# A change to a kernel

A Trainium2 kernel in raw Bass. Each change is traced through the code before it is run; then its result is given, and at the end why.

## The inputs

From the reference program:

~~~python
D_MODEL = 1024
BATCH = 1
SEQ = 256
DEPTH = 2
CHUNK = 64
N_A = DEPTH // 2
N_B = DEPTH - N_A
RET_HEADS = 4
RET_DK = D_MODEL // RET_HEADS
RET_DV = 2 * RET_DK
RET_V = RET_HEADS * RET_DV
MLA_HEADS = 8
QK_NOPE = 128
QK_ROPE = 64
V_HEAD = 128
Q_LORA = 256
KV_LORA = 128
Q_BLOCK = 128
N_EXPERTS = 16
N_GROUPS = 4
EXPERTS_PER_GROUP = N_EXPERTS // N_GROUPS
TOP_K = 2
D_EXPERT = 512
ROPE_THETA = 10000.0
EPS = 1e-6
kernel_name = "yoco_retention_mla_grouped_moe"
_drawn_inputs = setup_inputs
def setup_inputs(seed: int = 0) -> dict:
    key = jax.random.key(seed)
    ks = jax.random.split(key, 32)
    f32 = jnp.float32
    D = D_MODEL
    def nrm(k, shape, fan_in, mult=1.0):
        return jax.random.normal(k, shape, f32) * (mult * fan_in ** -0.5)
    def gain(k, shape):
        return 1.0 + 0.02 * jax.random.normal(k, shape, f32)
    offset = jax.random.randint(ks[2], (BATCH, 1), 0, 4096, dtype=jnp.int32)
    positions = offset + jnp.arange(SEQ, dtype=jnp.int32)[None, :]
    return {
        "x": jax.random.normal(ks[0], (BATCH, SEQ, D), f32),
        "c": jax.random.normal(ks[1], (BATCH, D), f32),
        "positions": positions,
        "w_mod": nrm(ks[3], (DEPTH, D, 6 * D), D, 0.5),
        "b_mod": 0.02 * jax.random.normal(ks[4], (DEPTH, 6 * D), f32),
        "norm_mix": gain(ks[5], (DEPTH, D)),
        "norm_ffn": gain(ks[6], (DEPTH, D)),
        "ret_w_in": nrm(ks[7], (N_A, D, 2 * D + 2 * RET_V), D),
        "ret_w_out": nrm(ks[8], (N_A, RET_V, D), RET_V),
        "w_mod_kv": nrm(ks[9], (D, 2 * D), D, 0.5),
        "b_mod_kv": 0.02 * jax.random.normal(ks[10], (2 * D,), f32),
        "norm_kv": gain(ks[11], (D,)),
        "mla_w_kv_a": nrm(ks[12], (D, KV_LORA + QK_ROPE), D),
        "mla_kv_norm": gain(ks[13], (KV_LORA,)),
        "mla_w_kv_b": nrm(ks[14], (KV_LORA, MLA_HEADS * (QK_NOPE + V_HEAD)), KV_LORA),
        "mla_w_q_a": nrm(ks[15], (N_B, D, Q_LORA), D),
        "mla_q_norm": gain(ks[16], (N_B, Q_LORA)),
        "mla_w_q_b": nrm(ks[17], (N_B, Q_LORA, MLA_HEADS * (QK_NOPE + QK_ROPE)), Q_LORA),
        "mla_w_o": nrm(ks[18], (N_B, MLA_HEADS * V_HEAD, D), MLA_HEADS * V_HEAD),
        "router_w": nrm(ks[19], (D, N_EXPERTS), D),
        "router_b": 0.01 * jax.random.normal(ks[20], (N_EXPERTS,), f32),
        "moe_w_gate": nrm(ks[21], (DEPTH, N_EXPERTS, D, D_EXPERT), D),
        "moe_w_up": nrm(ks[22], (DEPTH, N_EXPERTS, D, D_EXPERT), D),
        "moe_w_down": nrm(ks[23], (DEPTH, N_EXPERTS, D_EXPERT, D), D_EXPERT),
        "final_norm": gain(ks[24], (D,)),
    }
def setup_inputs(seed=0):
    import zlib
    import numpy as np
    out = dict(_drawn_inputs(seed))
    spreads = {}
    factors = {'b_mod_kv': 4.69,
     'norm_kv': 8.0,
     'mla_kv_norm': 8.0,
     'mla_q_norm': 8.0,
     'final_norm': 2.86}
    for name, (base, spread) in spreads.items():
        noise = np.random.default_rng([zlib.crc32(name.encode()), seed]).standard_normal(out[name].shape)
        drawn = base * np.exp(spread * noise) if base else spread * noise
        out[name] = __import__('jax').numpy.asarray(drawn.astype(out[name].dtype))
    for name, factor in factors.items():
        out[name] = (out[name] * factor).astype(out[name].dtype)
    return out
~~~

## The kernel

This version passes the check below. Parts that the changes do not touch are left out, as marked.

~~~python
from contextlib import ExitStack
import numpy as np
import concourse.bass as bass
from concourse import mybir
F32 = mybir.dt.float32
I32 = mybir.dt.int32
ALU = mybir.AluOpType
ACT = mybir.ActivationFunctionType
AX = mybir.AxisListType
P = 128
D = 1024
KT = D // P
# ... lines 13 to 16 left out
MH, NOPE, ROPE, VH = 8, 128, 64, 128
HALF = ROPE // 2
QL, KVL = 256, 128
NE, NG, EG = 16, 4, 4
DE = 512
PAIRS = NE // 2
SLOTS = 64
ROUNDS = SEQ // SLOTS
CH = 64
SOFT = float(NOPE + ROPE) ** -0.5
RING = 6
C_IDENT = 0
C_TRI = C_IDENT + P
C_ONES = C_TRI + P
# ... lines 31 to 33 left out
C_ROW = C_SUM4 + NE
# ... lines 35 to 40 left out
C_ALL = C_DECAY + RH * SEQ
# ... lines 42 to 64 left out
MODV = [(0, 0), (0, 1), (0, 2), (0, 3), (0, 4), (0, 5), (2, 0), (2, 1)] + [(1, i) for i in range(6)]
FIRST_MOD = 4
# ... lines 67 to 74 stand in the diff
        FOLDED[(_v, _half)] = len(FOLDED) + 1
MOD_STORED = {}
for _v, _w in enumerate(MODV):
# ... lines 78 to 89 stand in the diff
    ROUND_MODS.append(list(range(_m, _m + MODS_PER_ROUND[_r])))
    _m += len(ROUND_MODS[-1])
    if _r >= EARLY:
        STREAM.append(("win", _r))
    if _r > EARLY:
# ... lines 95 to 111 stand in the diff
            return ctx.enter_context(nc.sbuf_tensor(name, shape, dt))
        def sem(name):
            return ctx.enter_context(nc.semaphore(name))
# ... lines 115 to 119 left out
        gate = sb("gate", [P, 4, D])
        part = sb("part", [P, 2, D])
        cst = sb("cst", [P, C_ALL])
        rows, late = acc[0:N_ROWS, 0, :], acc[0:N_LATE, 1, :]
        gains = sb("gains", [3, P])
        cols = sb("cols", [P, KT, N_ROWS])
        cols_n = sb("cols_n", [P, KT, N_ROWS])
        gcol = sb("gcol", [P, KT, N_LATE])
        gcol_n = sb("gcol_n", [P, KT, N_LATE])
        ffn_n = sb("ffn_n", [P, 2, 2, KT])
        ffn_scale = sb("ffn_scale", [P, KT])
        wrm = sb("wrm", [P, KT, 32])
        shifted = sb("shifted", [P, NE])
        fixed = sb("fixed", [P, NE])
        logit = sb("logit", [P, TT, NE])
        eps = sb("eps", [P, 1])
        lat_gain = sb("lat_gain", [P, 3])
# ... lines 137 to 142 stand in the diff
        msq, var, root, rstd = stat[:, 0:4], stat[:, 4:8], stat[:, 8:12], stat[:, 12:16]
# ... lines 144 to 147 left out
        cmp1 = sb("cmp1", [P, TT * NG * EG * EG])
# ... lines 149 to 159 left out
        row_id = sb("row_id", [P, 1], I32)
# ... lines 161 to 169 left out
        at = [0]
# ... lines 171 to 184 left out
        prod = take(1024).rearrange("p (f s) -> p f s", f=2)
        at[0] = spare
# ... lines 187 to 193 stand in the diff
        def yT(k):
# ... lines 195 to 198 left out
        at[0] = kept
# ... lines 200 to 209 left out
        at[0] = kept
        hnT = take(2048).rearrange("p (k s) -> p k s", s=SEQ)
        oT = hnT
# ... lines 213 to 227 left out
        bank = [ctx.enter_context(nc.psum_tensor(f"bank{i}", [P, 512], F32)) for i in range(8)]
        mla_bank = bank[4:] + bank[:4]
        att_bank = [mla_bank[7], mla_bank[0], mla_bank[5]]
        ident = cst[:, C_IDENT:C_IDENT + P]
        tri = cst[:, C_TRI:C_TRI + P]
        ones = cst[:, C_ONES:C_ONES + P]
        slots0 = cst[:, C_SLOT:C_SLOT + SLOTS]
        outs = [nc.dram_tensor(f"outs{l}", (2 * SEQ, D), F32, kind="Internal").ap() for l in range(2)]
        def tok(tt):
            return slice(tt * P, (tt + 1) * P)
# ... lines 238 to 241 left out
        landed = [[sem(f"landed{f}_{i}") for i in range(RING)] for f in range(2)]
# ... lines 243 to 245 left out
        x_in = [sem(f"x_in{i}") for i in range(TT)]
        small_in, pos_in, cst_in, decay_in, gb_in, fn_in, router_in = (
            sem(n) for n in ("small_in", "pos_in", "cst_in", "decay_in", "gb_in", "fn_in", "router_in"))
        raw_dve, raw_act = sem("raw_dve"), sem("raw_act")
        rows_turned, cols_copied, c_silu = (sem(n) for n in ("rows_turned", "cols_copied", "c_silu"))
        angles_ready, trig_ready = sem("angles_ready"), sem("trig_ready")
# ... lines 252 to 259 stand in the diff
            sem(n) for n in ("win_done", "rope_mult", "rope_done", "v_copied", "g_silu"))
        ret_scores, inner_ready, o_done, o_var, o_root, o_norm, yh_ready, yh_turned, yT_copied = (
            sem(n) for n in ("ret_scores", "inner_ready", "o_done", "o_var", "o_root", "o_norm",
                             "yh_ready", "yh_turned", "yT_copied"))
        mix_done, h_prod, h_ready = sem("mix_done"), sem("h_prod"), sem("h_ready")
        h_turned, ht_act, ht_dve, prep_ready, fixed_done, fixed_copied = (
# ... lines 266 to 277 left out
        kv_done, kv_act, kv_dve, qb_done, qb_act, qb_dve, kr_mult, kr_ready, qr_mult, qr_ready = (
            sem(n) for n in ("kv_done", "kv_act", "kv_dve", "qb_done", "qb_act", "qb_dve", "kr_mult",
                             "kr_ready", "qr_mult", "qr_ready"))
# ... lines 281 to 287 left out
        S = {n: sem(n) for n in MOE}
# ... lines 289 to 293 left out
            def step(self, eng, ins):
                self.n += 1
                ins.then_inc(self.s, 1)
                eng.wait_ge(self.s, self.n)
        block = ctx.enter_context(nc.Block())
        @block.sync
        def _(sp):
            def source(kind, n):
                if kind == "mod":
                    m, b = MODV[n // 2]
                    w = t["w_mod_kv"] if m == 2 else t["w_mod"][m]
                    if n < FIRST_MOD:
                        c = (1 - n % 2) * D + (n // 2) * 512
                        return w[:, c:c + 512].rearrange("(p k) n -> p k n", p=P)
                    return w[:, b * D:(b + 1) * D].rearrange("(p k) n -> p k n", p=P)[:, 4 * (n % 2):4 * (n % 2) + 4, :]
                if kind == "win":
                    b = WIN[n]
                    return t["ret_w_in"][0, :, b * 512:(b + 1) * 512].rearrange("(k p) n -> p k n", p=P)
                if kind == "wout":
                    return t["ret_w_out"][0, n * 512:(n + 1) * 512, :].rearrange("(p k) n -> p k n", p=P)
                if kind == "kva":
                    return t["mla_w_kv_a"].rearrange("(p k) n -> p k n", p=P)
                if kind == "qa":
                    return t["mla_w_q_a"][0].rearrange("(p k) n -> p k n", p=P)
                if kind == "kvb":
                    return t["mla_w_kv_b"].rearrange("(k p) n -> p k n", p=P)
                if kind == "qb":
                    return t["mla_w_q_b"][0].rearrange("(k p) n -> p k n", p=P)
                n = int(kind[2])
                return t["mla_w_o"][0, n * 512:(n + 1) * 512, :].rearrange("(k p) n -> p k n", p=P)
            def load(i, src, halves=(0, 1)):
                if len(src.shape) == 4:
                    dst = slot(i).rearrange("p (a k n) -> p a k n", a=2, k=2)
                    for f in halves:
                        sp.dma_start(dst[:, f], src[:, f]).then_inc(landed[f][i % RING], 16)
                    return
                k, n = src.shape[1], src.shape[2]
                dst = slot(i)[:, 0:k * n].rearrange("p (k n) -> p k n", k=k)
                for f in halves:
                    ks, ns = slice(0, k), slice(f * n // 2, (f + 1) * n // 2)
                    if k > 1:
                        ks, ns = slice(f * k // 2, (f + 1) * k // 2), slice(0, n)
                    sp.dma_start(dst[:, ks, ns], src[:, ks, ns]).then_inc(landed[f][i % RING], 16)
            def matrix(l, pair, j):
                w = t[("moe_w_gate", "moe_w_up", "moe_w_down")[j // 2]][l]
                w = w[bass.ds(pair * 2 + j % 2, 1)]
                if j < 4:
# ... lines 341 to 347 stand in the diff
                if (kind, n) == ("wout", 3):
                    s, v = mix_done, 4
                sp.wait_ge(s, v)
# ... lines 351 to 370 left out
            for l in range(2):
# ... lines 372 to 400 left out
                def freed(j, begun):
                    if j == 0:
                        sp.wait_ge(S["gate_done"], begun)
                    if j == 2:
                        sp.wait_ge(S["up_done"], begun * 2)
                    if j == 4:
                        sp.wait_ge(S["down_done"], begun * 2)
# ... lines 408 to 438 left out
                for f in range(2):
                    for j in range(4, 6):
                        load(base + 14 + j, matrix(l, 3, j), (f,))
                with sp.Fori(4, PAIRS) as pair:
                    begun = sp.value_load(bounds[l][0:1, bass.ds(pair, 1)], min_val=1, max_val=ROUNDS * PAIRS * (l + 1))
# ... lines 444 to 452 stand in the diff
            sp.wait_ge(stored, 16 * TT)
        @block.tensor
        def _(pe):
# ... lines 456 to 459 left out
            def keep_warm(n, b):
                for _ in range(n):
                    pe.matmul(bank[b][:], ones, cst[:, 0:512], start=True, stop=True)
# ... lines 463 to 494 left out
            def mod_fold(m):
                pe.wait_ge(mod_sum, m + 1)
                v, f = divmod(m, 2)
                for j in range(4):
# ... lines 499 to 524 stand in the diff
                for k in range(KT):
# ... lines 526 to 572 left out
            for r in range(EARLY, 12):
# ... lines 574 to 598 left out
                if r >= 4 and r % 2 == 0:
# ... lines 600 to 609 left out
                                        start=(f == 0), stop=(f == 1))
# ... lines 611 to 616 stand in the diff
                    pe.wait_ge(g_silu, 2 * hd + 2)
# ... lines 618 to 623 left out
            def wout(i, tt):
# ... lines 625 to 638 left out
            pe.wait_ge(o_norm, 8)
# ... lines 640 to 667 stand in the diff
                n = 1 + 2 * l
                def turn_h(tt, f):
                    for j in range(4):
                        k = 4 * f + j
                        at = bank[(5, 6, 7, 4)[2 * tt + f]][:, j * P:(j + 1) * P]
                        if tt == 1 and f == 1 and j >= 2:
                            at = bank[6][:, (j - 2) * P:(j - 1) * P]
# ... lines 675 to 700 left out
                for tt in range(TT):
# ... lines 702 to 708 stand in the diff
                ins.then_inc(counted, 1)
                pe.matmul(bank[4][:, 0:TT * NE], tri, chosen[:].rearrange("p t e -> p (t e)"), start=True, stop=False)
                pe.matmul(bank[4][:, NE:2 * NE], ones, chosen[:, 0, :], start=False, stop=True).then_inc(ranked, 1)
                keep_warm(1, 5)
# ... lines 713 to 718 stand in the diff
                    chosen_slots = pick_last if last else pick
                    with pe.Fori(begin, end) as u:
                        pe.wait_ge(S["picked"], u + pair + (PAIRS - 1) * l + (0 if last else 1))
# ... lines 722 to 840 left out
            def item(name, k):
# ... lines 842 to 844 left out
            kva = item("kva", 0)[:, 0:KT * 192].rearrange("p (k n) -> p k n", k=KT)
            pe.wait_ge(xn_dve, 8)
            pe.wait_ge(xn_act, 8)
            for tt in range(TT):
                for k in range(KT):
# ... lines 850 to 856 stand in the diff
                    ins = pe.matmul(mla_bank[5][:, f * SEQ:(f + 1) * SEQ], kr_w[:, f, k, :], hnT[:, k, :],
                                    start=(k == 0), stop=(k == KT - 1))
            ins.then_inc(kr_raw, 1)
            qa = item("qa", 0)[:, 0:KT * QL].rearrange("p (k n) -> p k n", k=KT)
            pe.wait_ge(xn_dve, 12)
            pe.wait_ge(xn_act, 12)
            for tt in range(TT):
                for k in range(KT):
# ... lines 865 to 872 stand in the diff
            pe.wait_ge(lat_norm, 4)
            for j in range(2):
                for tt in range(TT):
                    ins = pe.transpose(mla_bank[0][:, (2 * j + tt) * P:(2 * j + tt + 1) * P], qn[:, tt, j * P:(j + 1) * P], ident)
            ins.then_inc(lat_turned, 1)
# ... lines 878 to 883 stand in the diff
            pe.wait_ge(kr_mult, 2)
# ... lines 885 to 890 left out
            qb = item("qb", 0)[:, 0:2 * 1536].rearrange("p (k h n) -> p k h n", k=2, h=MH)
# ... lines 892 to 931 left out
            def attend(hd):
# ... lines 933 to 937 left out
# ... lines 938 to 943 stand in the diff
# ... lines 944 to 955 left out
            for i in range(2):
                w = item(f"wo{i}", 0).rearrange("p (k n) -> p k n", k=4)
# ... lines 958 to 970 stand in the diff
            A = act.activation
            act.dma_start(cst[:, 0:C_DECAY], t["constants"][:, 0:C_DECAY]).then_inc(cst_in, 16)
            act.dma_start(rows[13:15, :], t["norm_mix"]).then_inc(small_in, 16)
            act.dma_start(posi, t["positions"].to_broadcast([P, SEQ])).then_inc(pos_in, 16)
# ... lines 975 to 999 left out
            def modulate(n, dst, which, shift):
                for b in (1, 3):
                    act.wait_ge(y_turned, 2 * n + b + 1)
                    for f in range(2):
                        k = 2 * b + f
                        A(dst[:, k, :], bank[4 + b][:, f * SEQ:(f + 1) * SEQ], ACT.Identity,
                          bias=modc[:, shift + k:shift + k + 1],
# ... lines 1007 to 1009 left out
            A(cpad[:, :, 0], cols[:, :, 0], ACT.Silu).then_inc(c_silu, 1)
            squares_of(0)
            def copy_head(hd, g):
                act.wait_ge(yh_turned, 2 * hd + g + 1)
# ... lines 1014 to 1019 stand in the diff
# ... lines 1020 to 1032 left out
            for r in range(12):
# ... lines 1034 to 1050 left out
                    copy_head(hd - 1, 1)
# ... lines 1052 to 1061 stand in the diff
                    act.wait_ge(rt_sq, 3 * l + sq)
                    A(root[:, tt:tt + 1], msq[:, sq - 1:sq], ACT.Sqrt, bias=bias, scale=1.0 / D).then_inc(rt_root, 1)
                def copy_turned(b, q):
                    act.wait_ge(h_turned, 4 * l + q + 1)
                    A(xnT[:, 4 * (q % 2):4 * (q % 2) + 4, tok(q // 2)], bank[b][:].rearrange("p (k s) -> p k s", k=4), ACT.Copy).then_inc(ht_act, 1)
# ... lines 1067 to 1075 stand in the diff
                copy_turned(6, 1)
                act.wait_ge(h_ready, 4 * l + 4)
                A(y[:, 1, 512:1024], h[:, 1, 512:1024], ACT.Square, accum_out=msq[:, 2:3]).then_inc(rt_sq, 1)
# ... lines 1079 to 1113 left out
            act.dma_start(gate[:, 0, :], t["final_norm"].unsqueeze(0).to_broadcast([P, D])).then_inc(fn_in, 16)
# ... lines 1115 to 1122 stand in the diff
            for tt in range(TT):
                act.wait_ge(qa_raw, 1)
                A(qn[:, tt, :], mla_bank[6][:, tt * QL:(tt + 1) * QL], ACT.Square, accum_out=msq[:, 2 + tt:3 + tt]).then_inc(lat_sq, 1)
            act.wait_ge(lat_ms, 2)
            A(root[:, 0:4], var[:, 0:4], ACT.Sqrt).then_inc(lat_root, 1)
# ... lines 1128 to 1152 left out
            def head_out(hd):
                act.wait_ge(att_o, hd + 1)
                A(oT[:, hd, :], mla_bank[3 + hd % 2][:, 0:SEQ], ACT.Copy).then_inc(oT_ready, 1)
            head_exp(0)
            for hd in range(MH):
                if hd + 1 < MH:
                    head_exp(hd + 1)
                head_turned(hd)
# ... lines 1161 to 1166 stand in the diff
        def _(dve):
# ... lines 1168 to 1204 left out
            def scales(which, scol, gain):
                scale_steps.step(dve, dve.scalar_tensor_tensor(scale[:, which, :], modc[:, scol:scol + 8], 1.0,
                                                               gain, ALU.add, ALU.mult))
# ... lines 1208 to 1245 left out
            dve.wait_ge(angles_ready, 1)
# ... lines 1247 to 1262 stand in the diff
                    else:
# ... lines 1264 to 1278 stand in the diff
                    if MODV[v - 1] in GATES:
                        gate_store(v - 1, 1)
                elif MODV[v] in GATES:
                    gate_store(v, 0)
# ... lines 1283 to 1300 left out
            for r in range(12):
# ... lines 1302 to 1324 left out
                if r >= 4 and r % 2 == 1:
# ... lines 1326 to 1337 left out
                    for tt in range(TT):
# ... lines 1339 to 1374 stand in the diff
                    s = slice(n * 512, (n + 1) * 512)
                    dve.wait_ge(mix_done, 4 * l + i + 1)
                    dve.tensor_tensor(acc[:, tt, s], bank[banks[i]][:], gate[:, 2 * l, s], ALU.mult).then_inc(h_prod, 1)
                for i in range(3):
                    weighted(i)
                dve.wait_ge(rt_root, 2 * l + 1)
                dve.reciprocal(rstd[:, 0:1], root[:, 0:1]).then_inc(rstd_ready, 1)
                dve.wait_ge(rt_sq, 3 * l + 2)
                dve.tensor_scalar(msq[:, 3:4], msq[:, 1:2], 1.0 / D, EPS, ALU.mult, ALU.add).then_inc(rstd_ready, 1)
                weighted(3)
                dve.wait_ge(h_prod, 4 * l + 4)
                s = slice(512, 1024)
                dve.tensor_tensor(h[:, 1, s], h[:, 1, s], acc[:, 1, s], ALU.add).then_inc(h_ready, 1)
            def experts(l):
# ... lines 1389 to 1450 left out
                dve.tensor_tensor(pick.rearrange("p t (e s) -> p t e s", e=2), slots0.unsqueeze(1).unsqueeze(1).to_broadcast(four),
                                  place[:, :, 0:2].unsqueeze(3).to_broadcast(four), ALU.is_equal).then_inc(S["picked"], 1)
# ... lines 1453 to 1456 left out
                own.step(dve, dve.scalar_tensor_tensor(two_last[:, 1], rank_last, 0.5, chosen_last, ALU.is_gt, ALU.mult))
# ... lines 1458 to 1463 stand in the diff
                    dve.sem_inc(S["h_added"], 1)
# ... lines 1465 to 1502 left out
                if l == 0:
                    own.step(dve, dve.tensor_copy(boundf[:, 0:1], boundf[:, PAIRS:PAIRS + 1]))
# ... lines 1505 to 1518 stand in the diff
            dve.wait_ge(lat_root, 1)
            own.step(dve, dve.reciprocal(rstd[:, 0:4], root[:, 0:4]))
            for tt in range(TT):
                dve.tensor_scalar(cn[:, tt, :], mla_bank[4][:, tt * KVL:(tt + 1) * KVL], rstd[:, tt:tt + 1], None, ALU.mult).then_inc(lat_norm, 1)
            for tt in range(TT):
                dve.tensor_scalar(qn[:, tt, :], mla_bank[6][:, tt * QL:(tt + 1) * QL], rstd[:, 2 + tt:3 + tt], None, ALU.mult).then_inc(lat_norm, 1)
# ... lines 1525 to 1536 stand in the diff
                for i in range(2):
# ... lines 1538 to 1543 stand in the diff
            def head_max(hd):
# ... lines 1545 to 1564 left out
            for hd in range(MH):
# ... lines 1566 to 1572 stand in the diff
                inverse_rms(4, tt)
                dve.scalar_tensor_tensor(acc[:, tt, :], h[:, tt, :], rstd[:, tt:tt + 1], gate[:, 0, :],
                                         ALU.mult, ALU.mult).then_inc(h_ready, 1)
        @block.gpsimd
        def _(pool):
# ... lines 1578 to 1597 left out
            def experts(l):
# ... lines 1599 to 1607 left out
                def scatter(src, ids, landed):
                    pool.indirect_dma_start(out=outs[l], out_offset=bass.IndirectOffsetOnAxis(ap=ids, axis=0), in_=src,
                                            in_offset=None, bounds_check=2 * SEQ - 1, oob_is_err=False, engine_sem=S["issued"]).then_inc(landed, 16)
# ... lines 1611 to 1674 left out
                with pool.Fori(bound(slice(PAIRS - 1, PAIRS), PAIRS - 1), bound(slice(PAIRS, PAIRS + 1), PAIRS)) as u:
                    hold(S["info_done"], u + 2)
                    pick_of(pick_last, slot_last[:], place[:, :, NE - 2:NE]).then_inc(S["picked"], 1)
                    hold(S["picked"], (PAIRS - 1) * l + PAIRS - 1 + u + 1)
                    pool.tensor_scalar(slot_last[:], slot_last[:], float(SLOTS), None, ALU.add).then_inc(S["slots_ready"], 1)
                    hold(S["slots_ready"], PAIRS * l + PAIRS - 1 + u + 1)
                    pool.sem_inc(S["row_ready"], 1)
                    scatter(part[:, 0, :], row_id[:, 0:1], S["scattered"])
                    hold(S["scattered"], u * 16 + 16 * (l + 2))
                pool.sem_inc(S["slots_ready"], 1)
            into_h(0)
            router_rows(0)
            experts(0)
            kva = slot(MLA_AT)[:, 0:KT * 192].rearrange("p (k n) -> p k n", k=KT)
            for f in range(2):
                pool.wait_ge(landed[f][MLA_AT % RING], 16 * (MLA_AT // RING + 1))
            for f in range(2):
                src = kva[:, :, KVL + f * HALF:KVL + (f + 1) * HALF]
# ... lines 1693 to 1729 left out
~~~

## The check

Each version is built for the chip and then run in the instruction-level simulator with its race detector on. The run must end, and the outputs must be finite and agree with the reference within bounds. A version can fail by a data race, a semaphore race, a deadlock, NaN or inf, wrong values, a read of memory that it has not written, or a refusal by the build. The simulator fills memory that was never written with NaN and refuses most reads of bytes that still belong to an earlier tile.

## Change 1, to the kernel above

~~~diff
--- before.py
+++ after.py
@@ -67,8 +67,9 @@
 N_MOD = 2 * len(MODV)
 MOD_COL = {0: 0, 1: 48, 2: 96}
 GATES = {(0, 2): 0, (0, 5): 1, (1, 2): 2, (1, 5): 3}
-ROWV = [v for v in MODV[FIRST_MOD // 2:] if v not in GATES]
-VECS = [(0, 3), (2, 0), (1, 0), (1, 3)]
+ROW_PAIRS = [(3, 4), (6, 7), (8, 9), (11, 12)]
+ROW_OF = {v: (g, r) for g, pair in enumerate(ROW_PAIRS) for r, v in enumerate(pair)}
+LATE_MOD = 20
 FOLDED = {}
 for _v, _w in enumerate(MODV):
     for _half in range(2 if _w in GATES or 2 * _v < FIRST_MOD else 1):
@@ -78,12 +79,11 @@
     for _half in range(2 if _w in GATES or 2 * _v < FIRST_MOD else 0):
         MOD_STORED[(_v, _half)] = len(MOD_STORED) + 1
 FOLDED_ALL = [max(n for (w, _), n in FOLDED.items() if w == v) for v in range(len(MODV))]
-LAST_ROW = max(v for v in range(len(MODV)) if MODV[v] not in GATES)
 N_ROWS, N_LATE = 15, 5
 WIN = [0, 2, 1, 3] + [b for h in range(RH) for b in (4 + h, 8 + h)]
 EARLY = 3
 STREAM = [("mod", 0), ("mod", 1), ("win", 0), ("win", 1), ("win", 2), ("mod", 2), ("mod", 3)]
-MODS_PER_ROUND = (0, 0, 1, 3, 2, 2, 2, 2, 2, 2, 2, 2)
+MODS_PER_ROUND = (0, 0, 0, 1, 2, 2, 2, 2, 2, 2, 2, 1)
 ROUND_MODS = []
 _m = FIRST_MOD
 for _r in range(12):
@@ -95,17 +95,17 @@
         STREAM += [("mod", m) for m in ROUND_MODS[-1]]
     elif _r == EARLY:
         STREAM += [("mod", m) for m in range(FIRST_MOD, _m)]
-LAST_MODS = list(range(_m, N_MOD))
-STREAM += [("wout", i) for i in range(3)] + [("mod", m) for m in LAST_MODS[:3]] + [("wout", 3)]
-STREAM += [("mod", m) for m in LAST_MODS[3:]]
+assert _m == LATE_MOD
+STREAM += [("wout", i) for i in range(4)]
 N_RET = len(STREAM)
 OUTSIDE = 4
 ARENA = 11520
-MOE_AT = [N_RET, N_RET + 6 * PAIRS - OUTSIDE + 6]
 MLA_AT = N_RET + 6 * PAIRS - OUTSIDE
-MLA_ITEMS = ["kva", "qa", "kvb", "qb", "wo0", "wo1"]
+MLA_ITEMS = [("kva", 0), ("qa", 0), ("kvb", 0), ("qb", 0)] + [("mod", m) for m in range(LATE_MOD, LATE_MOD + 6)]
+MLA_ITEMS += [("wo0", 0), ("wo1", 0)] + [("mod", m) for m in range(LATE_MOD + 6, N_MOD)]
+MOE_AT = [N_RET, MLA_AT + len(MLA_ITEMS)]
 AT = {item: i for i, item in enumerate(STREAM)}
-AT.update({(name, 0): MLA_AT + i for i, name in enumerate(MLA_ITEMS)})
+AT.update({item: MLA_AT + i for i, item in enumerate(MLA_ITEMS)})
 def build_kernel(nc, t, out):
     with ExitStack() as ctx:
         def sb(name, shape, dt=F32):
@@ -137,6 +137,8 @@
         cpad = sb("cpad", [P, KT, 32])
         modc = sb("modc", [P, 112])
         scale = sb("scale", [P, 5, KT])
+        turned = sb("turned", [P, len(ROW_PAIRS), 2, KT])
+        row_late = sb("row_late", [64, 512])
         wr = sb("wr", [P, KT, 32])
         br = sb("br", [P, NE])
         stat = sb("stat", [P, 32])
@@ -187,7 +189,7 @@
         qT = take(2048).rearrange("p (k s) -> p k s", s=SEQ)
         kT = take(2048).rearrange("p (k s) -> p k s", s=SEQ)
         vh = take(2048).rearrange("p (b t n) -> p b t n", b=2, t=TT)
-        modrow = prod[0:64, 0, :]
+        row_tile = [prod[0:64, 0, :], prod[0:64, 1, :], prod[0:64, 0, :], row_late[:]]
         on, sg = acc[:, :, 0:512], acc[:, :, 512:1024]
         yTs = [y[:].rearrange("p t d -> p (t d)").rearrange("p (k s) -> p k s", s=SEQ),
                yT_late]
@@ -252,8 +254,8 @@
         dstep = sem("dstep")
         squares, meansq, roots, y_ready = (sem(n) for n in ("squares", "meansq", "roots", "y_ready"))
         y_turned, xn_dve, xn_act = sem("y_turned"), sem("xn_dve"), sem("xn_act")
-        scales_ready, rows_copied, vecs_turned, vecs_ready = (
-            sem(n) for n in ("scales_ready", "rows_copied", "vecs_turned", "vecs_ready"))
+        scales_ready, rows_copied, vecs_turned, vecs_ready, vecs_in, ffn_added = (
+            sem(n) for n in ("scales_ready", "rows_copied", "vecs_turned", "vecs_ready", "vecs_in", "ffn_added"))
         mod_step, mod_sum, mod_folded, mod_stored = (
             sem(n) for n in ("mod_step", "mod_sum", "mod_folded", "mod_stored"))
         win_done, rope_mult, rope_done, v_copied, g_silu = (
@@ -341,7 +343,7 @@
                     return w.rearrange("e (p k) n -> p (e k) n", p=P)
                 return w.rearrange("e (a p k) n -> p (e a) k n", p=P, a=2)
             def released(i):
-                kind, n = STREAM[i] if i < N_RET else (MLA_ITEMS[i - MLA_AT], 0)
+                kind, n = STREAM[i] if i < N_RET else MLA_ITEMS[i - MLA_AT]
                 s, v = {"mod": (mod_sum, n + 1), "win": (win_done, 2 * n + 2), "wout": (wo_used, n + 1),
                         "kva": (kr_raw, 1), "qa": (qa_raw, 1), "kvb": (kv_done, 8), "qb": (qb_done, 6),
                         "wo0": (wo_used, 4), "wo1": (mix_done, 8)}[kind]
@@ -444,9 +446,12 @@
                     reload(base + 14, pair, begun)
                 if l == 0:
                     total = sp.value_load(bounds[l][0:1, PAIRS:PAIRS + 1], min_val=PAIRS, max_val=ROUNDS * PAIRS * (l + 1))
-                    for j, kind in enumerate(MLA_ITEMS):
-                        freed(j, total)
-                        load(MLA_AT + j, source(kind, 0))
+                    for j, (kind, n) in enumerate(MLA_ITEMS):
+                        if j < RING:
+                            freed(j, total)
+                        else:
+                            released(MLA_AT + j - RING)
+                        load(MLA_AT + j, source(kind, n))
             for tt in range(TT):
                 sp.wait_ge(h_ready, 8 + tt + 1)
                 sp.dma_start(out[0, tok(tt), :], acc[:, tt, :]).then_inc(stored, 16)
@@ -499,26 +504,38 @@
                     o = bank[(6, 6, 4, 5)[m]][:, 4 * f + j:4 * f + j + 1]
                     ins = pe.matmul(o, part[:, v, f * 512 + j * P:f * 512 + (j + 1) * P], ones[:, 0:1], start=True, stop=True)
                 ins.then_inc(mod_folded, 1)
-            def gate_sum(v, n):
-                if v > FIRST_MOD // 2 or n:
+            def gate_sum(v, n, b=None):
+                if b is None and (v > FIRST_MOD // 2 or n):
                     pe.wait_ge(mod_stored, MOD_STORED[(v, n)] - 1)
-                pe.matmul(bank[5][:], ones, part[:, v % 2, n * 512:(n + 1) * 512], start=True, stop=True).then_inc(mod_folded, 1)
+                b = bank[5] if b is None else b
+                pe.matmul(b[:], ones, part[:, v % 2, n * 512:(n + 1) * 512], start=True, stop=True).then_inc(mod_folded, 1)
+            def row_sum(v, b):
+                pe.wait_ge(mod_sum, 2 * v + 2)
+                at = C_ROW + P - 1 - ROW_OF[v][1]
+                for g in range(2):
+                    ins = pe.matmul(b[32 * g:32 * g + 32, :], cst[:, at:at + 32], part[:, v % 2, g * 512:(g + 1) * 512],
+                                    start=(ROW_OF[v][1] == 0), stop=(ROW_OF[v][1] == 1))
+                ins.then_inc(mod_folded, 1)
             def mod_gather(m):
                 v, half = divmod(m, 2)
                 if half == 0:
                     if MODV[v - 1] in GATES and 2 * (v - 1) >= FIRST_MOD:
                         gate_sum(v - 1, 1)
                     return
-                pe.wait_ge(mod_sum, m + 1)
                 if MODV[v] in GATES:
+                    pe.wait_ge(mod_sum, m + 1)
                     gate_sum(v, 0)
                     return
-                row = ROWV.index(MODV[v])
-                at = C_ROW + P - 1 - row
-                for g in range(2):
-                    ins = pe.matmul(bank[4][32 * g:32 * g + 32, :], cst[:, at:at + 32], part[:, v % 2, g * 512:(g + 1) * 512],
-                                    start=(row == 0), stop=(v == LAST_ROW))
-                ins.then_inc(mod_folded, 1)
+                g, r = ROW_OF[v]
+                if g and r == 0:
+                    pe.wait_ge(rows_copied, g)
+                row_sum(v, bank[4])
+            def turn_ffn(g, b):
+                pe.wait_ge(rows_copied, g + 1)
+                for k in range(KT):
+                    ins = pe.matmul(b[:, 2 * k:2 * k + 2], row_tile[g][:, (k % 4) * P:(k % 4 + 1) * P],
+                                    ident[0:64, 32 * (k // 4):32 * (k // 4) + 2], start=True, stop=True)
+                ins.then_inc(vecs_turned, 1)
             keep_warm(3, 7)
             for tt in range(TT):
                 pe.wait_ge(y_ready, tt + 1)
@@ -611,6 +628,9 @@
                     ins.then_inc(ret_scores, 1)
                 for m in ROUND_MODS[r]:
                     mod_gather(m)
+                if r == 9:
+                    pe.wait_ge(mod_stored, MOD_STORED[(5, 1)])
+                    turn_ffn(0, bank[5])
                 if r >= 4 and r % 2 == 0 and hd:
                     turn_head(hd - 1, 1)
                 if r >= 4 and r % 2 == 1:
@@ -640,28 +660,14 @@
             wout(0, 1).then_inc(wo_used, 1)
             turn_head(3, 1)
             wout(1, 1).then_inc(wo_used, 1)
-            mod_gather(LAST_MODS[0])
             wout(2, 0)
-            mod_gather(LAST_MODS[1])
             wout(2, 1).then_inc(wo_used, 1)
-            mod_gather(LAST_MODS[2])
             pe.wait_ge(yT_copied, 8)
             wout(3, 0)
-            for m in LAST_MODS[3:]:
-                mod_gather(m)
-            pe.wait_ge(rows_copied, 1)
-            for k in range(KT):
-                for g in range(2):
-                    ins = pe.matmul(bank[6][64 * g:64 * g + 64, 8 * k:8 * k + 8], modrow[:, k::KT],
-                                    ident[0:64, 32 * g:32 * g + 8], start=True, stop=True)
-            for k in range(KT):
-                ins = pe.matmul(bank[6][:, 64 + 8 * k:72 + 8 * k], modrow[:, (k % 4) * P:(k % 4 + 1) * P],
-                                ident[0:64, 32 * (k // 4):32 * (k // 4) + 8], start=True, stop=True)
-            ins.then_inc(vecs_turned, 1)
-            gate_sum(len(MODV) - 1, 1)
             wout(3, 1)
             def fixed_logits(l, b):
                 pe.wait_ge(prep_ready, l + 1)
+                pe.wait_ge(rows_copied, 3 + l)
                 pe.matmul(b[:, 0:NE], ones, shifted[:], start=True, stop=True).then_inc(fixed_done, 1)
             fixed_logits(0, bank[4])
             def experts(l):
@@ -702,7 +708,12 @@
                     ins = pe.matmul(bank[6][:, tt * NE:(tt + 1) * NE], parts[:, tok(tt)],
                                     cst[:, C_SUM4:C_SUM4 + NE], start=True, stop=True)
                 ins.then_inc(logits, 1)
-                keep_warm(2, 7)
+                if l == 0:
+                    keep_warm(2, 7)
+                else:
+                    pe.wait_ge(mod_sum, N_MOD)
+                    gate_sum(13, 0, bank[1])
+                    gate_sum(13, 1, bank[2])
                 pe.wait_ge(chosen_ready, l + 1)
                 for tt in range(TT):
                     ins = pe.matmul(bank[7][:, 0:NE], ones, chosen[:, tt, :], start=(tt == 0), stop=(tt == 1))
@@ -713,6 +724,8 @@
                 pe.wait_ge(y_ready, 2 * n + 2)
                 pe.wait_ge(bounds_ready, l + 1)
                 pe.wait_ge(table_ready, l + 1)
+                if l:
+                    pe.wait_ge(mod_stored, MOD_STORED[(13, 1)])
                 if l == 0:
                     pe.sem_inc(S["info_done"], 1)
                 def rounds(pair, begin, end, here, w, last=False):
@@ -850,7 +863,6 @@
                     ins = pe.matmul(mla_bank[4][:, tt * KVL:(tt + 1) * KVL], hnT[:, k, tok(tt)], kva[:, k, 0:KVL],
                                     start=(k == 0), stop=(k == KT - 1))
             ins.then_inc(ck_raw, 1)
-            fixed_logits(1, mla_bank[7])
             for f in range(2):
                 pe.wait_ge(rope_w, f + 1)
                 for k in range(KT):
@@ -865,8 +877,11 @@
                     ins = pe.matmul(mla_bank[6][:, tt * QL:(tt + 1) * QL], xnT[:, k, tok(tt)], qa[:, k, :],
                                     start=(k == 0), stop=(k == KT - 1))
             ins.then_inc(qa_raw, 1)
+            pe.wait_ge(mod_sum, LATE_MOD + 2)
+            pe.wait_ge(kr_mult, 2)
+            gate_sum(10, 0, mla_bank[5])
+            gate_sum(10, 1, mla_bank[3])
             pe.wait_ge(lat_norm, 2)
-            pe.wait_ge(fixed_copied, 2)
             for tt in range(TT):
                 ins = pe.transpose(mla_bank[7][:, tok(tt)], cn[:, tt, :], ident)
             ins.then_inc(lat_turned, 1)
@@ -878,6 +893,8 @@
             kvb = item("kvb", 0)[:, 0:2048].rearrange("p (h n) -> p h n", h=MH)
             pe.wait_ge(ckT_ready, 1)
             for b in range(4):
+                if b == 2:
+                    pe.wait_ge(mod_stored, MOD_STORED[(10, 1)])
                 for j in range(2):
                     ins = pe.matmul(mla_bank[1 + b][:, j * SEQ:(j + 1) * SEQ], kvb[:, 2 * b + j, 0:NOPE], ckT, start=True, stop=True)
                 ins.then_inc(kv_done, 1)
@@ -938,6 +955,8 @@
                 pe.matmul(b[:, 0:P], v[:, 0, :], probT[:, hd % 2, 0:P], start=True, stop=True)
                 pe.matmul(b[:, P:SEQ], v[:, 0, :], probT[:, hd % 2, P:SEQ], start=True, stop=False)
                 pe.matmul(b[:, P:SEQ], v[:, 1, :], probT[:, hd % 2, SEQ:SEQ + P], start=False, stop=True).then_inc(att_o, 1)
+            pe.wait_ge(qr_mult, 4)
+            row_sum(11, mla_bank[6])
             pe.wait_ge(qb_act, 2)
             pe.wait_ge(qb_dve, 2)
             pe.wait_ge(qr_ready, 2)
@@ -958,13 +977,19 @@
                 for tt in range(TT):
                     for n in range(2):
                         for kk in range(4):
-                            ins = pe.matmul(mla_bank[(5, 6, 7, 0)[2 * tt + n]][:], oT[:, 4 * i + kk, tok(tt)],
+                            ins = pe.matmul(mla_bank[(5, 7, 0, 4)[2 * tt + n]][:], oT[:, 4 * i + kk, tok(tt)],
                                             w[:, kk, n * 512:(n + 1) * 512],
                                             start=(i == 0 and kk == 0), stop=(i == 1 and kk == 3))
                         if i == 1:
                             ins.then_inc(mix_done, 1)
                         elif tt == 1 and n == 1:
                             ins.then_inc(wo_used, 1)
+                        if (i, tt, n) == (0, 1, 0):
+                            row_sum(12, mla_bank[6])
+                        if (i, tt, n) == (1, 0, 0):
+                            turn_ffn(3, mla_bank[2])
+                        if (i, tt, n) == (1, 1, 0):
+                            fixed_logits(1, mla_bank[3])
             experts(1)
         @block.scalar
         def _(act):
@@ -1014,6 +1039,17 @@
                 k = 4 * hd + 2 * g
                 A(yTs[k // 8][:, k % 8:k % 8 + 2, :], bank[7][:].rearrange("p (k s) -> p k s", k=2),
                   ACT.Copy).then_inc(yT_copied, 1)
+            def copy_rows(g, b):
+                act.wait_ge(mod_folded, FOLDED_ALL[ROW_PAIRS[g][1]])
+                if g == 2:
+                    act.wait_ge(vecs_in, 64)
+                    act.wait_ge(vecs_turned, 1)
+                A(row_tile[g], b[0:64, :], ACT.Copy).then_inc(rows_copied, 1)
+                act.wait_ge(rows_copied, g + 1)
+                if g:
+                    act.wait_ge(vecs_in, 32 * g)
+                for r in range(2):
+                    act.dma_start(turned[:, g, r, :], row_tile[g][r:64:32, :].rearrange("g (p k) -> g p k", k=KT)).then_inc(vecs_in, 16)
             def modulate_half(f):
                 act.wait_ge(scales_ready, f + 1)
                 act.wait_ge(mod_stored, 2 * f + 2)
@@ -1052,10 +1088,11 @@
                 if r >= 4 and r % 2 == 1:
                     act.wait_ge(o_var, hd + 1)
                     A(root[:, 0:2], var[:, 0:2], ACT.Sqrt).then_inc(o_root, 1)
+                if r in (7, 9):
+                    copy_rows(0 if r == 7 else 1, bank[4])
             copy_head(3, 0)
             copy_head(3, 1)
-            act.wait_ge(mod_folded, FOLDED_ALL[LAST_ROW])
-            A(modrow, bank[4][0:64, :], ACT.Copy).then_inc(rows_copied, 1)
+            copy_rows(2, bank[4])
             def experts(l):
                 n = 1 + 2 * l
                 def root_of(tt, sq, bias):
@@ -1067,9 +1104,8 @@
                 act.wait_ge(h_ready, 4 * l + 2)
                 A(y[:, 0, :], h[:, 0, :], ACT.Square, accum_out=msq[:, 0:1]).then_inc(rt_sq, 1)
                 root_of(0, 1, eps[:])
-                if l == 0:
-                    act.wait_ge(fixed_done, 1)
-                    A(fixed[:], bank[4][:, 0:NE], ACT.Copy).then_inc(fixed_copied, 1)
+                act.wait_ge(fixed_done, l + 1)
+                A(fixed[:], bank[(4, 7)[l]][:, 0:NE], ACT.Copy).then_inc(fixed_copied, 1)
                 act.wait_ge(h_ready, 4 * l + 3)
                 A(y[:, 1, 0:512], h[:, 1, 0:512], ACT.Square, accum_out=msq[:, 1:2]).then_inc(rt_sq, 1)
                 copy_turned(5, 0)
@@ -1115,8 +1151,6 @@
             squares_of(2)
             modulate(2, hnT, 4, MOD_COL[2])
             modulate(2, xnT, 2, MOD_COL[1])
-            act.wait_ge(fixed_done, 2)
-            A(fixed[:], mla_bank[7][:, 0:NE], ACT.Copy).then_inc(fixed_copied, 1)
             for tt in range(TT):
                 act.wait_ge(ck_raw, 1)
                 A(cn[:, tt, :], mla_bank[4][:, tt * KVL:(tt + 1) * KVL], ACT.Square, accum_out=msq[:, tt:tt + 1]).then_inc(lat_sq, 1)
@@ -1161,6 +1195,7 @@
                 if hd:
                     head_out(hd - 1)
             head_out(MH - 1)
+            copy_rows(3, mla_bank[6])
             experts(1)
             squares_of(4)
         @block.vector
@@ -1247,16 +1282,17 @@
             own.step(dve, dve.scalar_tensor_tensor(crem, rem, -1.0, rem, ALU.mult, ALU.max))
             dve.tensor_scalar(crem, crem, -1.0, float(np.pi / 2), ALU.mult, ALU.add).then_inc(angles_ready, 1)
             steps = Count(mod_step)
-            def mod_main(m):
+            def mod_main(m, ks=(0, 1, 2, 3)):
                 v, half = divmod(m, 2)
                 i = AT[("mod", m)]
                 w = slot(i).rearrange("p (k n) -> p k n", k=4)
                 o = part[:, v % 2, :]
-                for f in range(2):
-                    dve.wait_ge(landed[f][i % RING], 16 * (i // RING + 1))
-                if half == 0:
-                    dve.wait_ge(mod_folded, FOLDED_ALL[v - 2])
-                for k in range(4):
+                if ks[0] == 0:
+                    for f in range(2):
+                        dve.wait_ge(landed[f][i % RING], 16 * (i // RING + 1))
+                    if half == 0:
+                        dve.wait_ge(mod_folded, FOLDED_ALL[v - 2])
+                for k in ks:
                     c = cpad[:, 4 * half + k, 0:1]
                     if half == 0 and k == 0:
                         ins = dve.tensor_scalar(o, w[:, k, :], c, None, ALU.mult)
@@ -1264,15 +1300,35 @@
                         ins = dve.scalar_tensor_tensor(o, w[:, k, :], c, o, ALU.mult, ALU.add)
                     if half == 0 or k < 3:
                         steps.step(dve, ins)
+                if ks[-1] < 3:
+                    return
                 if half == 0:
                     dve.sem_inc(mod_sum, 1)
                 else:
                     ins.then_inc(mod_sum, 1)
-            def gate_store(v, n):
+            def gate_store(v, n, b=None):
                 dve.wait_ge(mod_folded, FOLDED[(v, n)])
                 dve.wait_ge(gb_in, 16 * 4)
                 o = gate[:, GATES[MODV[v]], n * 512:(n + 1) * 512]
-                dve.tensor_tensor(o, bank[5][:], o, ALU.add).then_inc(mod_stored, 1)
+                b = bank[5] if b is None else b
+                dve.tensor_tensor(o, b[:], o, ALU.add).then_inc(mod_stored, 1)
+            def vectors(g, bias):
+                c = (MOD_COL[0] + 3 * KT, MOD_COL[2], MOD_COL[1], MOD_COL[1] + 3 * KT)[g]
+                dve.wait_ge(vecs_in, 32 * (g + 1))
+                dve.tensor_tensor(modc[:, c:c + 16].rearrange("p (r k) -> p r k", r=2), turned[:, g], bias.rearrange("p k v -> p v k"),
+                                  ALU.add).then_inc(vecs_ready, 1)
+                dve.wait_ge(vecs_ready, g + 1)
+            def ffn_vectors(l, b):
+                dve.wait_ge(vecs_turned, l + 1)
+                own.step(dve, dve.tensor_tensor(ffn_n[:, l], b[:, 0:16].rearrange("p (k r) -> p r k", r=2),
+                                                cols_n[:, :, 4 + 6 * l:6 + 6 * l].rearrange("p k v -> p v k"), ALU.add))
+            def router_prep(l):
+                own.step(dve, dve.scalar_tensor_tensor(ffn_scale[:], ffn_n[:, l, 1], 1.0, gcol_n[:, :, 2 + l], ALU.add, ALU.mult))
+                dve.wait_ge(router_in, 32)
+                own.step(dve, dve.tensor_tensor(wrm[:], wr[:], ffn_scale[:].unsqueeze(2).to_broadcast([P, KT, 32]), ALU.mult))
+                moved = cmp1[:, 0:KT * NE].rearrange("p (k e) -> p k e", e=NE)
+                own.step(dve, dve.tensor_tensor(moved, wr[:, :, 0:NE], ffn_n[:, l, 0].unsqueeze(2).to_broadcast([P, KT, NE]), ALU.mult))
+                dve.tensor_reduce(shifted[:], moved.rearrange("p k e -> p e k"), AX.X, ALU.add).then_inc(prep_ready, 1)
             def mod_store(m):
                 v, half = divmod(m, 2)
                 if half == 0:
@@ -1339,36 +1395,14 @@
                         dve.wait_ge(o_norm, 2 * hd + tt + 1)
                         dve.wait_ge(g_silu, 2 * hd + tt + 1)
                         dve.tensor_tensor(on[:, tt, :], on[:, tt, :], sg[:, tt, :], ALU.mult).then_inc(yh_ready, 1)
-            for i, m in enumerate(LAST_MODS):
-                mod_main(m)
-                if i:
-                    mod_store(m - 1)
-            mod_store(LAST_MODS[-1])
-            dve.wait_ge(vecs_turned, 1)
-            for w, b in VECS:
-                c = MOD_COL[w] + KT * b
-                n = ROWV.index((w, b))
-                src = bank[6][:, 0:64].rearrange("p (k r) -> p r k", k=KT)[:, n:n + 2]
-                bias = (gcol[:, :, 0:2] if w == 2 else cols[:, :, 1 + 6 * w + b:3 + 6 * w + b]).rearrange("p k v -> p v k")
-                dve.tensor_tensor(modc[:, c:c + 16].rearrange("p (r k) -> p r k", r=2), src, bias, ALU.add).then_inc(vecs_ready, 1)
-            dve.wait_ge(vecs_ready, 4)
+            vectors(0, cols[:, :, 4:6])
             scales(1, MOD_COL[0] + 32, gcol[:, :, 2])
+            ffn_vectors(0, bank[5])
+            router_prep(0)
+            vectors(1, gcol[:, :, 0:2])
+            scales(4, MOD_COL[2] + 8, gcol[:, :, 4])
+            vectors(2, cols[:, :, 7:9])
             scales(2, MOD_COL[1] + 8, cols[:, :, 14])
-            scales(3, MOD_COL[1] + 32, gcol[:, :, 3])
-            scales(4, MOD_COL[2] + 8, gcol[:, :, 4])
-            for w in range(2):
-                n = ROWV.index((w, 3))
-                src = bank[6][:, 64:128].rearrange("p (k r) -> p r k", k=KT)[:, n:n + 2]
-                own.step(dve, dve.tensor_tensor(ffn_n[:, w], src, cols_n[:, :, 4 + 6 * w:6 + 6 * w].rearrange("p k v -> p v k"), ALU.add))
-            def router_prep(l):
-                own.step(dve, dve.scalar_tensor_tensor(ffn_scale[:], ffn_n[:, l, 1], 1.0, gcol_n[:, :, 2 + l], ALU.add, ALU.mult))
-                dve.wait_ge(router_in, 32)
-                own.step(dve, dve.tensor_tensor(wrm[:], wr[:], ffn_scale[:].unsqueeze(2).to_broadcast([P, KT, 32]), ALU.mult))
-                moved = cmp1[:, 0:KT * NE].rearrange("p (k e) -> p k e", e=NE)
-                own.step(dve, dve.tensor_tensor(moved, wr[:, :, 0:NE], ffn_n[:, l, 0].unsqueeze(2).to_broadcast([P, KT, NE]), ALU.mult))
-                dve.tensor_reduce(shifted[:], moved.rearrange("p k e -> p e k"), AX.X, ALU.add).then_inc(prep_ready, 1)
-            router_prep(0)
-            gate_store(len(MODV) - 1, 1)
             def mixed(l, banks):
                 def weighted(i):
                     tt, n = i // 2, i % 2
@@ -1458,6 +1492,9 @@
                 own.step(dve, dve.tensor_reduce(in_last[:].rearrange("p t f -> p f t"), two_last, AX.X, ALU.add))
                 own.step(dve, dve.tensor_tensor(in_last[:], in_last[:], cst[:, C_BACK:C_BACK + 2 * TT].rearrange("p (t f) -> p t f", f=2), ALU.mult))
                 dve.tensor_scalar(back_id[:], in_last[:], float(NO_ROW), None, ALU.add).then_inc(back_ready, 1)
+                if l:
+                    gate_store(13, 0, bank[1])
+                    gate_store(13, 1, bank[2])
                 dve.wait_ge(bounds_ready, l + 1)
                 if l == 0:
                     dve.sem_inc(S["yg_ready"], 2)
@@ -1505,14 +1542,16 @@
             mixed(0, (0, 1, 2, 3))
             experts(0)
             normed(2)
-            router_prep(1)
             modulate(2, hnT, 4, MOD_COL[2])
             modulate(2, xnT, 2, MOD_COL[1])
+            mod_main(20)
+            mod_main(21)
             dve.wait_ge(kr_raw, 1)
             for i in range(2):
                 w = trig[:, 1, i:i + 1, :].to_broadcast([P, 2, SEQ])
                 dve.tensor_tensor(mprod[:, i, :].rearrange("p (f s) -> p f s", f=2),
                                   mla_bank[5][:].rearrange("p (f s) -> p f s", f=2), w, ALU.mult).then_inc(kr_mult, 1)
+            mod_main(22)
             dve.wait_ge(lat_sq, 4)
             dve.tensor_scalar(var[:, 0:2], msq[:, 0:2], 1.0 / KVL, EPS, ALU.mult, ALU.add).then_inc(lat_ms, 1)
             dve.tensor_scalar(var[:, 2:4], msq[:, 2:4], 1.0 / QL, EPS, ALU.mult, ALU.add).then_inc(lat_ms, 1)
@@ -1525,12 +1564,15 @@
             dve.wait_ge(lat_turned, 2)
             for j in range(2):
                 dve.tensor_scalar(qaT[:, j, :], mla_bank[0][:, j * SEQ:(j + 1) * SEQ], lat_gain[:, 1 + j:2 + j], None, ALU.mult).then_inc(qaT_ready, 1)
+            gate_store(10, 0, mla_bank[5])
+            gate_store(10, 1, mla_bank[3])
             for b in (2, 4):
                 dve.wait_ge(kv_done, b)
                 dve.tensor_copy(knT[:, 2 * (b - 1):2 * b, :], mla_bank[b][:].rearrange("p (k s) -> p k s", k=2)).then_inc(kv_dve, 1)
             for b in (1, 3):
                 dve.wait_ge(kv_done, 4 + b + 1)
                 dve.tensor_copy(vm[:, b // 2, 512:1024], mla_bank[(5, 6, 7, 0)[b]][:]).then_inc(kv_dve, 1)
+            mod_main(23, (0, 1))
             dve.wait_ge(kr_ready, 5)
             for f in range(2):
                 dve.wait_ge(qb_done, 1 + f)
@@ -1538,6 +1580,7 @@
                     w = trig[:, 1, i:i + 1, :].to_broadcast([P, 2, SEQ])
                     dve.tensor_tensor(mprod[:, 2 * f + i, :].rearrange("p (f s) -> p f s", f=2),
                                       mla_bank[5 + f][:].rearrange("p (f s) -> p f s", f=2), w, ALU.mult).then_inc(qr_mult, 1)
+            mod_main(23, (2, 3))
             for b in (2, 4):
                 dve.wait_ge(qb_done, 2 + b)
                 dve.tensor_copy(qnT[:, 2 * (b - 1):2 * b, :], mla_bank[b][:].rearrange("p (k s) -> p k s", k=2)).then_inc(qb_dve, 1)
@@ -1566,7 +1609,13 @@
                 head_scale(hd)
                 if hd + 2 < MH:
                     head_max(hd + 2)
-            mixed(1, (1, 2, 3, 4))
+            for m in range(24, N_MOD):
+                mod_main(m)
+            vectors(3, cols[:, :, 10:12])
+            scales(3, MOD_COL[1] + 32, gcol[:, :, 3])
+            ffn_vectors(1, mla_bank[2])
+            router_prep(1)
+            mixed(1, (1, 3, 4, 0))
             experts(1)
             dve.wait_ge(fn_in, 16)
             for tt in range(TT):
~~~

### Trace

1. Hunks in order.
- Constants: `ROW_PAIRS`, `ROW_OF`, `LATE_MOD`; new `MODS_PER_ROUND`; `STREAM` ends in four wouts; `MLA_ITEMS` holds mods 20-27; `MOE_AT` moves.
- Buffers and semaphores: `turned`, `row_late`, `row_tile`, `vecs_in`, `ffn_added`.
- SP: `released`, and MLA loads past the ring size.
- PE: `gate_sum` with a bank, `row_sum`, `turn_ffn`; round 9; late gate and row sums in mla banks 5, 3, 6; wout banks become (5,7,0,4); `fixed_logits(1)` moves to mla_bank[3].
- Act: `copy_rows` with two DMAs per pair; the `fixed` copy of layer 1 moves into `experts`.
- DVE: split `mod_main`, `vectors`, `ffn_vectors`, late mods, late gate stores, `mixed(1, (1, 3, 4, 0))`.

2. Do the counts hold? The rounds carry 1+7·2+1 = 16 mods, and 4+16 = 20 = `LATE_MOD`, so the assert passes. Round 3 has [4], round 7 [11,12], round 9 [15,16], round 11 [19]. N_RET = 7+9+16+4 = 36, MLA_AT = 80, and with 14 items MOE_AT = [36, 94]. MLA_AT+j is congruent to base+14+j modulo 6, so `freed(j, total)` still names the right slots.

3. `mod_folded`, by `FOLDED`: v2 5,6; v3 7; v4 8; v5 9,10; v6 11; v7 12; v8 13; v9 14; v10 15,16; v11 17; v12 18; v13 19,20. PE issues them in that order, the late ones as `gate_sum(10, ...)`, `row_sum(11)`, `row_sum(12)`, `gate_sum(13, ...)`. `mod_stored` runs to 12, with (10,1) = 10 and (13,1) = 12. Both agree.

4. Is bank 4 overwritten before its pair is copied? `if g and r == 0: pe.wait_ge(rows_copied, g)` covers v6 in round 8 and v8 in round 10. Act copies pair 0 at r=7 after `mod_folded` 8 and pair 1 at r=9 after 12. PE reaches 12 in its own round 9 gather, before any later step that Act might feed. No cycle shows. `fixed_logits(0)` has `pe.wait_ge(rows_copied, 3 + l)`.

5. Accumulation: v at r=0 starts and v at r=1 stops, in quadrants 0 and 1. The Trainium skill's PSUM page puts a first matmul's clearing at bank × written quadrant, so the two column tiles do not disturb each other. All 64 rows are written, the unused ones with zero sums.

6. `turn_ffn(0, bank[5])` follows `mod_stored` 8, so gate 5 has left bank 5. No later gate sum in the rounds uses bank 5. DVE reads it under `vecs_turned` 1 before `mixed(0)`, ahead of `turn_h`. Columns 2k+r match the `(k r)` view.

7. The DMA: `row_tile[g][r:64:32, :]` gives rows r and r+32, each 64×8, onto `turned[:, g, r, :]` of 128×8. Element 512g+8p+k lands at partition 64g+p, which is the old `modrow[:, k::KT]` layout. Partitions come from dim 0 and the last dim is contiguous. The shapes are [2,64,8] and [128,8]; whether the builder accepts equal counts in unlike shapes is not printed. `vecs_in`: Act waits 32·g before the next pair, and DVE waits 32·(g+1), the full sum of both DMAs. An intermediate value satisfies nothing.

8. Does `row_tile` reuse lose data? Pair 2 rewrites `prod[.., 0, ..]` after `vecs_in` 64 and `vecs_turned` 1, which end both readers of pair 0. Whether prod shares arena bytes with `vh` or `yT_late`, live in rounds 7-11, rests on lines left out; no verdict from it.

9. `vectors`: columns 24, 96, 48, 72 and biases 4:6, gcol 0:2, 7:9, 10:12 equal the old `VECS` arithmetic. `dve.wait_ge(vecs_ready, g + 1)` guards the read by `scales`. `vectors(2)` waits 96, so the last arena row read ends before `mixed(0)`.

10. SP late loads: mod22 waits `kr_raw` 1, mod23 `qa_raw` 1, mod24 `kv_done` 8, mod25 `qb_done` 6, wo0 `mod_sum` 21, wo1 22, mod26 23, mod27 24. DVE runs 20, 21 before the `kr_mult` products, 22 after, and 23 in halves around `qr_mult`. No load waits on something behind its own consumer. Part WAR: 20 needs folded 13, 22 needs 14, 24 needs 16, 26 needs 17; each is issued in time.

11. Late gate 10: mla 5 is free by `pe.wait_ge(kr_mult, 2)`, mla 3 (bank 7) by `xn_act` 12. The stores precede DVE's `kv_done` waits, and PE asks `mod_stored` 10 at b=2, just before writing mla 3. `lat_turned` 2 is already issued, so DVE gets there.

12. mla 6: `pe.wait_ge(qr_mult, 4)` frees it. `att_bank` is 7, 0, 5 and outputs use 3, 4; wout no longer touches 6. `row_sum(12)` completes it and `copy_rows(3, mla_bank[6])` reads it. PE's `turn_ffn(3)`, DVE's `vecs_turned` 2 and PE's `prep_ready` 2 form a forward chain.

13. Does wout on mla 4 overwrite head 7's output? The wait is in lines left out, but i=1 reads heads 4 to 7 of `oT` with no wait printed inside the loop, which implies it stands before the loop. (5,7,0,4) are banks 1, 3, 4, 0, as `mixed(1, ...)` reads.

14. Gate 13: banks 1 and 2 have been read by weighted(0) and `copy_rows(3)`. PE waits `mod_sum` 28, then `mod_stored` 12 before the rounds, so part and both banks are free, and later gate readers fed by PE are ordered.

15. `fixed` of layer 1: PE writes bank 7, and Act reads `bank[(4,7)[l]]` after `h_ready` 6. `turn_h(1, 0)` also writes bank 7. For layer 0 the shared bank is 4, which of the `turn_h` calls only `turn_h(1, 1)` writes. The old PE wait `fixed_copied` 2 is gone. If the omitted lines 675 to 700 wait for `fixed_copied` only before the last transpose, bank 7 races; if they wait by `l + 1` before `turn_h(1, 0)`, it closes. The printed lines do not settle it.

16. Weighing: every printed count, bank hand-over and load wait closes, and no certain fault was found. The riskiest new access is Act's bank 7 read against `turn_h(1, 0)`, whose guard is not visible; prod's earlier use comes second. On the printed lines the forecast is a pass, the late row bank being closed by `pe.wait_ge(qr_mult, 4)` and `rows_copied`. If it fails, a data race is likeliest.

Verdict before the run: it passes the check (chance of passing: 66 in 100).

### Result

The version failed with a data race.

~~~text
RaceCondition: Single-core race (core 0)
WRITE(part) without proper synchronization with prior op READ(part) that updates scattered to 144, but this WRITE only waited on scattered >= 128. The prior op is SDMA packets on SWDGE queue 0 (qPoolDynamic) engines 0,1,2,3,4,5,6,7,8,9,10,11,12,13,14,15 (#14 on engine 0).
Prior Instruction I-5133 :  PL DMACopy out=[dt.float32@outs0_set:[[1024, 512], [1, 1024]]] in=[dt.float32@part_set:[[2048, 128], [1, 1024]], dt.int32@row_id_set:[[1, 128], [1, 1]], R[Pool_val_511_5131]] queue=qPoolDynamic mode=Copy oob_is_err=False cce_op=AluOpType.bypass single_packet=False ant_dge_precooked=False  update:S[scattered]+=16 update:S[issued]++1
Current Instruction I-4330 : DVE TensorScalarPtr wait:S[mod_folded]>=13 out=[dt.float32@part_set:[[2048, 128], [1, 1024]]] in=[dt.float32@ring_set:[[24576, 128], [1, 1024]], dt.float32@cpad_set:[[256, 128], [1, 1]]] op0=AluOpType.mult reverse0=False op1=AluOpType.bypass reverse1=False apply_transpose=False is_tensor_scalar_addr=False is_scalar_tensor_tensor=False is_tensor_tensor_scan=False negate_second_output=False  update:S[mod_step]++1
~~~

## Trying a fix

The current instruction is DVE's first write of `mod_main(20)`: its `mod_folded>=13` is `FOLDED_ALL[8]`, and v = 10 selects `part[:, 0, :]`. The prior operation is Pool's scatter of `part[:, 0, :]`, which raises `scattered` to 144. In layer 0's last loop, u = 7 holds for 7·16 + 16·2 = 144. DVE has only 128 behind it, so `normed(2)` and the two `modulate` calls do not order the last read. The change set this off by placing modulation 20 there, waiting only for folds. A repair can put DVE behind Pool's hold. Pool reads `kva` after `experts(0)`; PE waits for `rope_w`, likely raised there, before `kr_raw`. Moving the existing `kr_raw` wait above `mod_main(20)` supplies that order without a data-dependent count. Modulation 22 already follows it.

~~~diff
--- before.py
+++ after.py
@@ -1545,7 +1545,7 @@
             modulate(2, hnT, 4, MOD_COL[2])
             modulate(2, xnT, 2, MOD_COL[1])
+            dve.wait_ge(kr_raw, 1)
             mod_main(20)
             mod_main(21)
-            dve.wait_ge(kr_raw, 1)
             for i in range(2):
                 w = trig[:, 1, i:i + 1, :].to_broadcast([P, 2, SEQ])
~~~

The write follows PE's `kr_raw`, hence likely Pool's `rope_w` and its hold at 144. PE reaches `kr_raw` before asking for `mod_sum` 22, and SP loads `kva` before both modulations, so no cycle appears and no count moves. The link through `rope_w` rests on left-out lines. The larger risk is a fault hidden so far: `fixed` of layer 1 on bank 7 against `turn_h(1, 0)`, whose guard is not printed. Chance of passing: 66 in 100.

The patched version passed the check.

The pass confirms that moving the wait orders this write after the scatter's read; the patched version was not run on a chip. It cures the fault and gives up overlap of modulations 20 and 21 with PE's `kr_raw` sums. A DVE wait on `rope_w` may be narrower. That Pool raises `rope_w` after its hold is a guess at left-out lines. "waiting only for folds" is false: `mod_main` also waits on `landed`.

## Why change 1 failed

The deciding rule is the race detector's: an engine's write to a DMA's source must be ordered after that DMA's completion, as by a wait that carries the DMA's full completion count to the writing engine. The Trainium skill's DMA page agrees that only the full semaphore increment shows completion. Before the change, all modulations ran before `experts(0)`, so no modulation wrote `part` after layer 0's scatters. Harm on a chip is unclear (not run): much DVE work lies between.

The trace in hindsight. The forecast was wrong. Step 10 says "Part WAR: 20 needs folded 13, 22 needs 14, 24 needs 16, 26 needs 17; each is issued in time." Those fold counts are right, but the step treats PE's sums as the only readers of `part`. The printed Pool line `scatter(part[:, 0, :], row_id[:, 0:1], S["scattered"])` is another reader, and the trace does not name it.

Placing `mod_main(20)` after `experts(0)` in DVE's order would have shown a new overwrite of a scatter's source. Fold 13 is issued in round 10, before any of layer 0's expert work, so it cannot stand for that read.

Step 16 weighed "every printed count, bank hand-over and load wait", so the DMA read of `part` never entered its forecast of a pass. It ranked bank 7 (step 15) and `prod` (step 8) as the main risks. The patched version keeps both arrangements and passes the check, so neither was the fault here. The folded numbers and ring positions in steps 2 and 3 are right.

To carry over. When writes to a buffer move past a phase that earlier ran after all of them, list every reader of that buffer on every engine, DMA sources included, and find for each a wait that the writer itself inherits. A wait for completion on the engine that issued the DMA does not order another engine by itself.
